# Transformer block with indexed sparse attention, gated convolution and PEER experts

A Trainium2 kernel in Tile, and a series of changes to it. Each change is traced through the code, then its result is given.

Phase one modulates and normalises the input, projects it, runs indexer top-64 attention and a gated convolution side by side, and adds the output projection to the residual xs. Most weights arrive as [128, D] blocks through `load` on the sync queue; most of these blocks are split by ScalarE and VectorE into a high and a low part and feed three matmuls per product in `mm3`. The generators indexer, knorm, qnorm, attend and conv_out are advanced one step at a time by `work` and `step`, so their instructions interleave with the projection matmuls. Phase two retrieves 16 experts per head and evaluates all 128 expert blocks densely, weighting them through B0 and B1. Reads, writes and slot reuse are ordered by semaphores derived from the order in which the code accesses each tile.

## The inputs

The reference program's inputs, by name, type and shape:

~~~text
x: float32 [1, 256, 1024]
c: float32 [1, 1024]
norm1_w: float32 [1024]
norm2_w: float32 [1024]
w_ada: float32 [1024, 6144]
b_ada: float32 [6144]
w_in: float32 [1024, 3656]
q_norm_w: float32 [64]
k_norm_w: float32 [64]
conv_w: float32 [3, 512]
conv_b: float32 [512]
attn_out_norm_w: float32 [512]
conv_out_norm_w: float32 [512]
w_out: float32 [1024, 1024]
peer_wq: float32 [1024, 2048]
peer_subkeys: float32 [8, 2, 128, 128]
peer_u: float32 [16384, 1024]
peer_v: float32 [16384, 1024]
~~~

## The kernel

This version passes the check below.

~~~python
from contextlib import ExitStack
import numpy as np
import concourse.bass as bass
import concourse.tile as tile
from concourse import mybir
F32 = mybir.dt.float32
F32R = mybir.dt.float32r
I32 = mybir.dt.int32
U32 = mybir.dt.uint32
AF = mybir.ActivationFunctionType
OP = mybir.AluOpType
AX = mybir.AxisListType
PSUM = bass.MemoryType.PSUM
D = 1024
L = 256
KD = D // 128
NT = L // 128
H = 8
HD = 64
EPS = 1e-6
NEG = -3.4028234663852886e38
HID = -1.0e30
IDX_TOPK = 64
IDX_SCALE = (64 ** -0.5) * (8 ** -0.5)
ATT_SCALE = HD ** -0.5
NJ = 128
PAIRS = [16 // (a + 1) for a in range(16)]
NC2 = sum(PAIRS)
GT = 4
AHEAD = 2
NF = 8
FULL = (6, 9, 12, 15, 20)
ADA_AFTER = {4: 2, **{n: 1 for n in range(23) if n != 4}}
MIX = [("c", 0), ("c", 1), ("c", 2), ("v", 0), ("v", 1), ("c", 3)]
STARTS = (0, 6, 7)
LATE = 6
PACE = {}
WARM = (20, 18)
BUDGET1 = 1.4
BUDGET = 1.38
J0 = 64
def layout(a):
    o = {}
    o["x"] = a["x"][0]
    o["ct"] = a["c"][0].reshape(KD, 128).T
    o["c_row"] = a["c"].reshape(1, D)
    w_ada = a["w_ada"].reshape(KD, 128, 6, D)
    o["w_gate"] = w_ada.transpose(2, 0, 1, 3)[[2, 5]]
    w_mod = a["w_ada"].reshape(D, 6, KD, 128).transpose(1, 2, 3, 0)
    o["w_mod"] = w_mod[[1, 0, 4, 3]]
    b_ada = a["b_ada"].reshape(6, D)
    o["b_gate"] = b_ada[[2, 5]]
    cols = [b_ada[1], b_ada[0], b_ada[4], b_ada[3], a["norm1_w"], a["norm2_w"]]
    o["cols"] = np.stack(cols).reshape(6, KD, 128).transpose(2, 0, 1)
    w = a["w_in"].reshape(KD, 128, -1)
    q, k, v, cb, cc, cx, iq = (w[:, :, i * 512:(i + 1) * 512] for i in range(7))
    ik = w[:, :, 3584:3648]
    iw = w[:, :, 3648:3656]
    def stat(z):
        n = z.shape[2] // 128
        return z.reshape(KD, 128, n, 128).transpose(2, 1, 0, 3)
    first = np.concatenate([stat(np.concatenate([ik] + [iw] * 8, axis=2)), stat(iq), stat(q)])
    o["w_first"] = first[:NF].transpose(2, 1, 0, 3)
    o["w_q3"] = first[NF:]
    o["w_c"] = np.stack([stat(cc), stat(cx), stat(cb)], axis=1)
    kv = np.stack([k, v])
    o["w_kv"] = kv.reshape(2, 2, 4, 128, 2, 256).transpose(0, 4, 1, 3, 2, 5)
    o["aow"] = a["attn_out_norm_w"].reshape(1, 512)
    o["qk_w"] = np.stack([np.tile(a["q_norm_w"], 2), np.tile(a["k_norm_w"], 2)], axis=1)
    o["conv"] = np.stack([a["conv_w"][0], a["conv_w"][1], a["conv_w"][2], a["conv_b"],
                          a["conv_out_norm_w"]]).reshape(5, 4, 128).transpose(2, 1, 0)
    o["w_out"] = a["w_out"].reshape(KD, 128, D)
    o["wq"] = stat(a["peer_wq"].reshape(KD, 128, 2048))
    o["sk"] = a["peer_subkeys"].reshape(16, 128, 128).transpose(2, 0, 1)
    o["pu"] = a["peer_u"].reshape(128, 128, KD, 128).transpose(1, 3, 2, 0)
    o["pv"] = a["peer_v"].reshape(128, 128, D).transpose(1, 0, 2)
    return {n: np.ascontiguousarray(z) for n, z in o.items()}
def flat(ap):
    return ap.rearrange("p a b -> p (a b)")
def body(tc, i, out):
    nc = tc.nc
    ctx = ExitStack()
    def pool(name, bufs=1, **kw):
        return ctx.enter_context(tc.tile_pool(name=name, bufs=bufs, **kw))
    keep = pool("keep")
    raws = pool("raws", 3)
    his = pool("his", 3)
    los = pool("los", 3)
    p_acc = pool("p_acc", 4, space=PSUM)
    p_mm = pool("p_mm", 2, space=PSUM)
    p_g = pool("p_g", 2, space=PSUM)
    raw_pools = [raws]
    turn = [0]
    count = [-1]
    def load(src):
        turn[0] += 1
        raw = raw_pools[turn[0] % len(raw_pools)].tile([128, D], F32, name="raw")
        nc.sync.dma_start(out=raw, in_=src)
        return raw
    def split(hi, lo, src):
        nc.scalar.copy(hi, src)
        nc.vector.tensor_tensor(lo, src, hi.bitcast(F32), op=OP.subtract)
    def mm3(ps, a, b, first, last):
        nc.tensor.matmul(ps, a[0], b[0], start=first, stop=False)
        nc.tensor.matmul(ps, a[0], b[1], start=False, stop=False)
        nc.tensor.matmul(ps, a[1], b[0], start=False, stop=last)
    def warm(n):
        ps = p_g.tile([128, 128], F32, name="pg")
        for _ in range(n):
            nc.tensor.matmul(ps, ones, ones, start=True, stop=True)
    queue = []
    loaded = []
    ahead = []
    def pump(depth):
        while queue and len(loaded) < depth:
            src, use = queue.pop(0)
            loaded.append((load(src), use))
    def advance():
        pump(1)
        raw, use = loaded.pop(0)
        if use is not None:
            use(raw)
            return
        count[0] += 1
        if count[0] in FULL:
            ahead.append((raw,))
            return
        hi = his.tile([128, D], F32R, name="hi")
        lo = los.tile([128, D], F32R, name="lo")
        split(hi, lo, raw)
        ahead.append((hi, lo))
    def fill(n=AHEAD, depth=1):
        while (queue or loaded) and len(ahead) < n:
            pump(depth)
            advance()
        pump(depth)
    def take():
        fill(1)
        return ahead.pop(0)
    ct = keep.tile([128, KD], F32, name="ct")
    nc.sync.dma_start(out=ct, in_=i["ct"])
    ones = keep.tile([128, 128], F32, name="ones")
    nc.vector.memset(ones, 1.0)
    iota = keep.tile([128, 128], F32, name="iota")
    nc.gpsimd.iota(iota, pattern=[[1, 128]], base=0, channel_multiplier=0,
                   allow_small_or_imprecise_dtypes=True)
    ident = keep.tile([128, 128], F32, name="ident")
    nc.gpsimd.affine_select(out=ident, in_=ones, pattern=[[-1, 128]], compare_op=OP.is_equal,
                            fill=0.0, base=0, channel_multiplier=1)
    eps = keep.tile([128, 1], F32, name="eps")
    nc.vector.memset(eps, EPS)
    sc = keep.tile([128, KD], F32, name="sc")
    xs = keep.tile([128, NT, D], F32, name="xs")
    gate2 = keep.tile([128, D], F32, name="gate2")
    h2h = keep.tile([128, KD, L], F32R, name="h2h")
    h2l = keep.tile([128, KD, L], F32R, name="h2l")
    p1 = ExitStack()
    p1.enter_context(tc.manual_schedule())
    def pool1(name, bufs=1, **kw):
        return p1.enter_context(tc.tile_pool(name=name, bufs=bufs, **kw))
    raws1 = pool1("raws1", 3)
    a1 = pool1("a1")
    wk = pool1("wk", 2)
    w1 = pool1("w1")
    raw_pools.append(raws1)
    def rstd(dst, ssq, n):
        nc.scalar.activation(out=dst, in_=ssq, func=AF.Sqrt, scale=1.0 / n, bias=eps)
        nc.vector.reciprocal(dst, dst)
    cr = a1.tile([128, D], F32, name="cr")
    nc.sync.dma_start(out=cr, in_=i["c_row"].broadcast_to([128, D]))
    nc.scalar.activation(out=cr, in_=cr, func=AF.Silu)
    nc.scalar.activation(out=sc, in_=ct, func=AF.Silu)
    for tb in range(NT):
        nc.sync.dma_start(out=xs[:, tb], in_=i["x"][tb * 128:(tb + 1) * 128])
    cols = a1.tile([128, 6, KD], F32, name="cols")
    nc.gpsimd.dma_start(out=cols, in_=i["cols"])
    gate1 = a1.tile([128, D], F32, name="gate1")
    nc.gpsimd.memset(gate1, 0.0)
    nc.gpsimd.dma_start(out=gate1[0:1], in_=i["b_gate"][0:1])
    qkw2 = a1.tile([128, 2], F32, name="qkw2")
    nc.gpsimd.dma_start(out=qkw2, in_=i["qk_w"])
    cw = a1.tile([128, 4, 5], F32, name="cw")
    nc.gpsimd.dma_start(out=cw, in_=i["conv"])
    aow = a1.tile([128, 512], F32, name="aow")
    nc.gpsimd.dma_start(out=aow, in_=i["aow"].broadcast_to([128, 512]))
    mc = a1.tile([128, 4, KD], F32, name="mc")
    def mod_col(m, k):
        def use(raw):
            nc.vector.tensor_tensor_reduce(out=raw, in0=raw, in1=cr, scale=1.0, scalar=0.0,
                                           op0=OP.mult, op1=OP.add, accum_out=mc[:, m, k:k + 1])
        return use
    def add_row(acc, k):
        def use(raw):
            nc.vector.scalar_tensor_tensor(acc, raw, sc[:, k:k + 1], acc, op0=OP.mult, op1=OP.add)
        return use
    def ready_cols(m, s):
        nc.vector.scalar_tensor_tensor(mc[:, m, s], mc[:, m, s], 1.0, cols[:, m, s], op0=OP.add, op1=OP.add)
        nc.vector.tensor_tensor(mc[:, m, s], mc[:, m, s], cols[:, 4 + m // 2, s], op=OP.mult)
        nc.vector.tensor_tensor(mc[:, m + 1, s], mc[:, m + 1, s], cols[:, m + 1, s], op=OP.add)
    side = []
    xr = a1.tile([128, NT], F32, name="xr")
    ss2 = a1.tile([128, NT, 2], F32, name="ss2")
    h1 = [a1.tile([128, KD, L], F32R, name=n) for n in ("h1h", "h1l")]
    hT = a1.tile([128, KD, L], F32, name="hT")
    def normed(tb):
        nc.vector.tensor_tensor(xr[:, tb:tb + 1], ss2[:, tb, 0:1], ss2[:, tb, 1:2], op=OP.add)
        rstd(xr[:, tb:tb + 1], xr[:, tb:tb + 1], D)
        dg = wk.tile([128, 128], F32, name="dg")
        nc.vector.tensor_scalar(dg, ident, xr[:, tb:tb + 1], None, op0=OP.mult)
        return dg
    def sumsq(tb, g):
        s = slice(g * 512, (g + 1) * 512)
        jk = wk.tile([128, 512], F32, name="jk")
        nc.scalar.activation(out=jk, in_=xs[:, tb, s], func=AF.Square, accum_out=ss2[:, tb, g:g + 1])
    def transposed(pt, tb, g, dg):
        for k in range(4):
            c = (g * 4 + k) * 128
            nc.tensor.matmul(pt[:, k], xs[:, tb, c:c + 128], dg, start=True, stop=True)
    pf = [p_acc.tile([128, 2, L], F32, name="acc") for _ in range(NF // 2)]
    def low(k):
        nc.vector.tensor_tensor(h1[1][:, k], hT[:, k], h1[0][:, k].bitcast(F32), op=OP.subtract)
    def chunk(k):
        def use(raw):
            ready_cols(0, slice(k, k + 1))
            v = hT[:, k]
            nc.scalar.activation(out=v, in_=v, func=AF.Identity, scale=mc[:, 0, k:k + 1], bias=mc[:, 1, k:k + 1])
            nc.scalar.copy(h1[0][:, k], v)
            for n in range(NF):
                nc.tensor.matmul(pf[n // 2][:, n % 2], raw[:, n * 128:n * 128 + 128], v,
                                 start=k == 0 and n % 2 == 0, stop=k == KD - 1 and n % 2 == 1)
            if k:
                low(k - 1)
        return use
    W = [(i["w_kv"][0, u, kh].rearrange("p k c -> p (k c)"), None) for u in range(2) for kh in range(2)]
    W += [(i["w_q3"][0].rearrange("p k c -> p (k c)"), None)]
    for z, n in MIX:
        if z == "c":
            W += [(i["w_c"][n, z].rearrange("p k c -> p (k c)"), None) for z in range(3)]
        else:
            W += [(i["w_kv"][1, n, kh].rearrange("p k c -> p (k c)"), None) for kh in range(2)]
    W += [(i["w_out"][n], None) for n in range(KD)]
    W += [(i["wq"][hp].rearrange("p k c -> p (k c)"), None) for hp in range(16)]
    W += [(i["pu"][j].rearrange("p k c -> p (k c)"), None) for j in range(NJ)]
    ada = [(i["w_gate"][0, k], add_row(gate1, k)) for k in range(KD)]
    ada += [(i["w_mod"][m, k], mod_col(m, k)) for m in (2, 3) for k in range(KD)]
    for k in range(KD):
        queue.append((i["w_mod"][0, k], mod_col(0, k)))
        queue.append((i["w_mod"][1, k], mod_col(1, k)))
        queue.append((i["w_first"][k].rearrange("p n c -> p (n c)"), chunk(k)))
    for n, w in enumerate(W):
        queue.append(w)
        for _ in range(ADA_AFTER.get(n, 0)):
            queue.append(ada.pop(0))
    assert not ada
    for j in range(NJ):
        if j >= 16 and j % 8 == 0 and j < 80:
            k = (j - 16) // 8
            queue.append((i["w_gate"][1, k], add_row(gate2, k)))
        queue.append((i["pv"][j], None))
    pump(6)
    for tb in range(NT):
        for g in range(2):
            sumsq(tb, g)
    advance()
    dgs = [normed(tb) for tb in range(NT)]
    for tb in range(NT):
        for g in range(2):
            pt = p_mm.tile([128, 4, 128], F32, name="mm")
            transposed(pt, tb, g, dgs[tb])
            nc.scalar.copy(hT[:, g * 4:g * 4 + 4, tb * 128:tb * 128 + 128], pt)
    for n in range(1, 3 * KD):
        pump(6)
        advance()
    low(KD - 1)
    fill(AHEAD, 6)
    wa = pool1("wa", 2)
    a2 = pool1("a2")
    iqT = a1.tile([128, 4, L], F32, name="iqT")
    ikT = a1.tile([128, L], F32, name="ikT")
    iwT = a1.tile([128, L], F32, name="iwT")
    iwt = a1.tile([128, NT, 8], F32, name="iwt")
    kn = a1.tile([128, NT, 512], F32, name="kn")
    vt = a1.tile([128, NT, 512], F32, name="vt")
    kT = a1.tile([128, 4, L], F32, name="kT")
    qT = a1.tile([128, 4, L], F32, name="qT")
    ssk = a1.tile([128, NT, H], F32, name="ssk")
    rk = a1.tile([128, NT, H], F32, name="rk")
    rq = a1.tile([128, NT, H], F32, name="rq")
    qkw = a1.tile([128, 1], F32, name="qkw")
    nc.vector.tensor_scalar(qkw, qkw2[:, 0:1], qkw2[:, 1:2], ATT_SCALE, op0=OP.mult, op1=OP.mult)
    blk = a1.tile([128, 2], F32, name="blk")
    nc.vector.memset(blk, 0.0)
    nc.vector.memset(blk[0:64, 0:1], 1.0)
    nc.vector.memset(blk[64:128, 1:2], 1.0)
    ymh = a1.tile([128, KD, L], F32R, name="ymh")
    yml = a1.tile([128, KD, L], F32R, name="yml")
    yc = a1.tile([128, 4, L], F32, name="yc")
    rc = a1.tile([128, L], F32, name="rc")
    ysq = kn.rearrange("p t (n c) -> p (t n) c", c=L)
    SS = [128 * (tb + 1) for tb in range(NT)]
    TS = [slice(tb * 128, tb * 128 + 128) for tb in range(NT)]
    isc = [a1.tile([128, SS[tb]], F32, name=f"isc{tb}") for tb in range(NT)]
    mb = [a1.tile([128, SS[tb]], F32, name=f"mb{tb}") for tb in range(NT)]
    state = {}
    done = set()
    def four(k):
        pp = (p_g, p_mm)[(k // 2) % 2]
        return pp, ("pg", "mm")[(k // 2) % 2]
    def indexer():
        ps = p_mm.tile([128, NT, 8], F32, name="mm")
        for tb in range(NT):
            nc.tensor.matmul(ps[:, tb], iwT[64:72, TS[tb]], ident[64:72, 64:72], start=True, stop=True)
        nc.vector.tensor_scalar(iwt, ps, IDX_SCALE, None, op0=OP.mult)
        yield 1
        prev = []
        for hp in range(5):
            cur = []
            if hp < 4:
                n = 0
                for h in (2 * hp, 2 * hp + 1):
                    for tb in range(NT):
                        p = slice((h % 2) * 64, (h % 2) * 64 + 64)
                        pp, tag = four(n)
                        n += 1
                        sp = pp.tile([128, SS[tb]], F32, name=tag)
                        nc.tensor.matmul(sp, iqT[p, hp, TS[tb]], ikT[p, :SS[tb]], start=True, stop=True)
                        cur.append((h, tb, sp))
            nxt = []
            for h, tb, sp in cur:
                rl = wk.tile([128, SS[tb]], F32, name=f"rl{tb}")
                nc.scalar.activation(out=rl, in_=sp, func=AF.Relu)
                nxt.append((h, tb, rl))
            for h, tb, rl in prev:
                if h == 0:
                    nc.vector.tensor_scalar(isc[tb], rl, iwt[:, tb, h:h + 1], None, op0=OP.mult)
                else:
                    nc.vector.scalar_tensor_tensor(isc[tb], rl, iwt[:, tb, h:h + 1], isc[tb],
                                                   op0=OP.mult, op1=OP.add)
            prev = nxt
            yield 1
        for tb in range(NT):
            nc.gpsimd.affine_select(out=isc[tb], in_=isc[tb], pattern=[[-1, SS[tb]]], compare_op=OP.is_ge,
                                    fill=NEG, base=tb * 128, channel_multiplier=1)
        yield 1
        mx = [a1.tile([128, 8], F32, name=f"mx{tb}") for tb in range(NT)]
        work = [a1.tile([128, SS[tb]], F32, name=f"work{tb}") for tb in range(NT)]
        cur = isc
        for r in range(IDX_TOPK // 8):
            for tb in range(NT):
                nc.vector.max(out=mx[tb], in_=cur[tb])
            for tb in range(NT):
                nc.vector.match_replace(out=work[tb], in_to_replace=mx[tb], in_values=cur[tb], imm_value=NEG)
            cur = work
            if r % 3:
                yield 1
        for tb in range(NT):
            nc.vector.tensor_tensor(mb[tb], work[tb], isc[tb], op=OP.is_equal)
        for tb in range(NT):
            nc.vector.tensor_scalar(mb[tb], mb[tb], HID, None, op0=OP.mult)
        state["mask"] = True
        yield 1
    def knorm():
        rstd(rk, ssk, HD)
        for tb in range(NT):
            kv = kn[:, tb].rearrange("p (h d) -> p h d", d=64)
            nc.vector.tensor_tensor(kv, kv, rk[:, tb, :, None].to_broadcast([128, H, HD]), op=OP.mult)
        yield 1
        for tb in range(NT):
            pt = p_mm.tile([128, 4, 128], F32, name="mm")
            for n in range(4):
                nc.tensor.transpose(pt[:, n], kn[:, tb, n * 128:n * 128 + 128], ident)
            nc.scalar.activation(out=kT[:, :, TS[tb]], in_=pt, func=AF.Copy, scale=qkw)
        state["k"] = True
        yield 1
    sq4 = vt.rearrange("p t (n c) -> p (t n) c", c=L)
    def qnorm():
        pq = p_mm.tile([128, NT, H], F32, name="mm")
        for n in range(4):
            for tb in range(NT):
                nc.tensor.matmul(pq[:, tb, 2 * n:2 * n + 2], sq4[:, n, TS[tb]], blk, start=True, stop=True)
        rstd(rq, pq, HD)
        yield 1
    mxs = a1.tile([128, NT, H], F32, name="mxs")
    rs = a1.tile([128, NT, H], F32, name="rs")
    ssa = a1.tile([128, NT], F32, name="ssa")
    ra = a1.tile([128, NT], F32, name="ra")
    nm = a1.tile([128, NT, H], F32, name="nm")
    yas = {}
    def attend(tb):
        S, t = SS[tb], TS[tb]
        ml = a2.tile([128, H, S], F32, name=f"ml{tb}")
        for g in range(2):
            for n in range(4):
                h = g * 4 + n
                p = slice((h % 2) * 64, (h % 2) * 64 + 64)
                pp, tag = four(n)
                sp = pp.tile([128, S], F32, name=tag)
                nc.tensor.matmul(sp, qT[p, h // 2, t], kT[p, h // 2, :S], start=True, stop=True)
                nc.vector.tensor_tensor_reduce(out=ml[:, h], in0=sp, in1=mb[tb], scale=1.0, scalar=NEG,
                                               op0=OP.add, op1=OP.max, accum_out=mxs[:, tb, h:h + 1])
            yield 1
        nc.vector.scalar_tensor_tensor(nm[:, tb], mxs[:, tb], -1.0, rq[:, tb], op0=OP.mult, op1=OP.mult)
        for h in range(H):
            nc.scalar.activation(out=ml[:, h], in_=ml[:, h], func=AF.Exp, scale=rq[:, tb, h:h + 1],
                                 bias=nm[:, tb, h:h + 1], accum_out=rs[:, tb, h:h + 1])
            if h % 2:
                yield 1
        nc.vector.reciprocal(rs[:, tb], rs[:, tb])
        pts = []
        for g in range(2):
            for sb in range(tb + 1):
                pt = p_mm.tile([128, 4, 128], F32, name="mm")
                for n in range(4):
                    nc.tensor.transpose(pt[:, n], ml[:, g * 4 + n, sb * 128:sb * 128 + 128], ident)
                sT = wa.tile([128, 4, 128], F32, name=f"sT{tb}{sb}")
                nc.scalar.copy(sT, pt)
                pts.append(sT)
            yield 1
        while not state.get("v"):
            yield 1
        po = p_g.tile([128, H, HD], F32, name="pg")
        for h in range(H):
            for sb in range(tb + 1):
                nc.tensor.matmul(po[:, h], pts[(h // 4) * (tb + 1) + sb][:, h % 4],
                                 vt[:, sb, h * 64:h * 64 + 64], start=sb == 0, stop=sb == tb)
        ya = wa.tile([128, H, HD], F32, name="ya")
        nc.vector.tensor_tensor(ya, po, rs[:, tb, :, None].to_broadcast([128, H, HD]), op=OP.mult)
        yield 1
        sq = wk.tile([128, 512], F32, name="sq")
        nc.scalar.activation(out=sq, in_=flat(ya), func=AF.Square, accum_out=ssa[:, tb:tb + 1])
        yas[tb] = ya
        yield 1
    def attend_out():
        rstd(ra, ssa, 512)
        for tb in range(NT):
            nc.vector.scalar_tensor_tensor(flat(yas[tb]), flat(yas[tb]), ra[:, tb:tb + 1], aow,
                                           op0=OP.mult, op1=OP.mult)
        yield 1
        for tb in range(NT):
            pt = p_mm.tile([128, 4, 128], F32, name="mm")
            for n in range(4):
                nc.tensor.transpose(pt[:, n], flat(yas[tb])[:, n * 128:n * 128 + 128], ident)
            split(ymh[:, 0:4, TS[tb]], yml[:, 0:4, TS[tb]], pt)
        done.add(0)
        yield 1
    def conv_out():
        pss = p_mm.tile([128, L], F32, name="mm")
        for n in range(4):
            nc.tensor.matmul(pss, ones, ysq[:, n], start=n == 0, stop=n == 3)
        yield 1
        nc.scalar.activation(out=rc, in_=pss, func=AF.Sqrt, scale=1.0 / 512, bias=eps)
        nc.vector.reciprocal(rc, rc)
        yield 1
        for n in range(4):
            y = yc[:, n]
            nc.vector.tensor_tensor(y, y, rc, op=OP.mult)
            nc.scalar.activation(out=ymh[:, 4 + n], in_=y, func=AF.Copy, scale=cw[:, n, 4:5])
            if n % 2:
                yield 1
        for n in range(4):
            nc.vector.scalar_tensor_tensor(yml[:, 4 + n], yc[:, n], cw[:, n, 4:5], ymh[:, 4 + n].bitcast(F32),
                                           op0=OP.mult, op1=OP.subtract)
        done.add(1)
        yield 1
    def ev_copy(dst):
        def f(ps):
            nc.scalar.copy(dst, ps[0])
        return f
    def ev_ik(ps):
        nc.scalar.copy(ikT[0:64], ps[0][0:64])
        nc.scalar.copy(ikT[64:128], ps[0][0:64])
        nc.scalar.copy(iwT[64:72], ps[0][64:72])
    def ev_k(u):
        def f(ps):
            for tb in range(NT):
                dst = kn[:, tb, u * 256:u * 256 + 256]
                nc.scalar.copy(dst, ps[tb])
                sq = wk.tile([128, 4, 64], F32, name="sq")
                nc.scalar.activation(out=flat(sq), in_=dst, func=AF.Square)
                nc.vector.tensor_reduce(out=ssk[:, tb, u * 4:u * 4 + 4], in_=sq, axis=AX.X, op=OP.add)
        return f
    def ev_v(u):
        def f(ps):
            for tb in range(NT):
                nc.scalar.copy(vt[:, tb, u * 256:u * 256 + 256], ps[tb])
            state["v"] = u == 1
        return f
    def ev_q(n):
        def f(ps):
            nc.scalar.copy(qT[:, n], ps[0])
            nc.scalar.activation(out=sq4[:, n], in_=ps[0], func=AF.Square)
        return f
    def ev_cc(n):
        def f(ps):
            state["cc"] = wk.tile([128, L], F32, name="cc")
            nc.scalar.copy(state["cc"], ps[0])
            state["up"] = wk.tile([128, L + 2], F32, name="up")
            nc.gpsimd.memset(state["up"][:, 0:2], 0.0)
        return f
    def ev_cx(n):
        def f(ps):
            up = state["up"]
            nc.vector.tensor_tensor(up[:, 2:], ps[0], state["cc"], op=OP.mult)
            y = yc[:, n]
            nc.vector.tensor_scalar(y, up[:, 0:L], cw[:, n, 0:1], cw[:, n, 3:4], op0=OP.mult, op1=OP.add)
            for j in range(1, 3):
                nc.vector.scalar_tensor_tensor(y, up[:, j:j + L], cw[:, n, j:j + 1], y, op0=OP.mult, op1=OP.add)
        return f
    def ev_cb(n):
        def f(ps):
            y = yc[:, n]
            nc.vector.tensor_tensor(y, ps[0], y, op=OP.mult)
            nc.scalar.activation(out=ysq[:, n], in_=y, func=AF.Square)
        return f
    def mm_T(ps, w, half):
        for k in range(half * 4, half * 4 + 4):
            s = slice(k * 128, k * 128 + 128)
            if len(w) == 1:
                nc.tensor.matmul(ps[0], w[0][:, s], hT[:, k], start=k == 0, stop=k == KD - 1)
                continue
            mm3(ps[0], (w[0][:, s], w[1][:, s]), (h1[0][:, k], h1[1][:, k]), k == 0, k == KD - 1)
    def mm_kv(kh):
        def f(ps, w, half):
            for k4 in range(half * 2, half * 2 + 2):
                k = kh * 4 + k4
                s = slice(k4 * 256, k4 * 256 + 256)
                for tb in range(NT):
                    if len(w) == 1:
                        nc.tensor.matmul(ps[tb], hT[:, k, TS[tb]], w[0][:, s], start=k == 0, stop=k == KD - 1)
                        continue
                    mm3(ps[tb], (h1[0][:, k, TS[tb]], h1[1][:, k, TS[tb]]), (w[0][:, s], w[1][:, s]),
                        k == 0, k == KD - 1)
        return f
    evs = [ev_ik] + [ev_copy(iqT[:, n]) for n in range(4)] + [ev_q(n) for n in range(NF - 5)]
    for n in range(NF):
        evs[n]([pf[n // 2][:, n % 2]])
    jobs = []
    for u in range(2):
        jobs += [(mm_kv(0), 2, None), (mm_kv(1), 0, ev_k(u))]
    jobs += [(mm_T, 1, ev_q(n)) for n in range(NF - 5, 4)]
    for z, n in MIX:
        if z == "c":
            jobs += [(mm_T, 1, ev_cc(n)), (mm_T, 1, ev_cx(n)), (mm_T, 1, ev_cb(n))]
        else:
            jobs += [(mm_kv(0), 2, None), (mm_kv(1), 0, ev_v(n))]
    starts = dict(zip(STARTS, (indexer(), knorm(), qnorm())))
    pend = None
    ps = None
    mid = None
    late = {}
    def step(tb):
        if tb in late and next(late[tb], 0) == 0:
            late.pop(tb)
    def work(times=1):
        if len(yas) == NT and not late:
            side.append(attend_out())
            yas[NT] = None
        for z in list(side):
            for _ in range(times):
                if next(z, 0) == 0:
                    side.remove(z)
                    break
    for n, (mm, banks, ev) in enumerate(jobs):
        if n in starts:
            side.append(starts[n])
        if n >= LATE and state.get("k") and state.pop("mask", False):
            late[0], late[1] = attend(0), attend(1)
        w = take()
        fill(AHEAD, 6)
        if banks:
            ps = [p_acc.tile([128, 256], F32, name="acc") for _ in range(banks)]
        mm(ps, w, 0)
        step(0)
        mm(ps, w, 1)
        if pend is not None:
            pend()
        pend = (lambda ev=ev, ps=ps: ev(ps)) if ev is not None else None
        step(1)
        work(PACE.get(n, 1))
    pend()
    side.append(conv_out())
    def row_done(acc):
        for n in range(2):
            s = slice(n * 512, (n + 1) * 512)
            ps = p_mm.tile([128, 512], F32, name="mm")
            nc.tensor.matmul(ps, ones, acc[:, s], start=True, stop=True)
            nc.scalar.copy(acc[:, s], ps)
    po = [[p_acc.tile([128, 512], F32, name="acc") for _ in range(2)] for _ in range(NT)]
    def out_proj(n, tb, w, ds=(0, 1)):
        k = n
        t = TS[tb]
        for d in ds:
            s = slice(d * 512, d * 512 + 512)
            mm3(po[tb][d], (ymh[:, k, t], yml[:, k, t]), (w[0][:, s], w[1][:, s]), n == 0, n == KD - 1)
    ws = {}
    for n in range(KD):
        ws[n] = take()
        fill(min(AHEAD, KD - 1 - n), 6)
        while n // 4 not in done:
            for tb in range(NT):
                step(tb)
            work()
        if n < KD - 2:
            for tb in range(NT):
                out_proj(n, tb, ws[n])
                step(tb)
        if n == 0:
            row_done(gate1)
        work()
    def after(tb):
        for d in range(2):
            s = slice(d * 512, d * 512 + 512)
            tmp = wa.tile([128, 512], F32, name="tmp", tag="ya")
            nc.vector.tensor_tensor(tmp, po[tb][d], gate1[:, s], op=OP.mult)
            nc.vector.tensor_tensor(xs[:, tb, s], xs[:, tb, s], tmp, op=OP.add)
            sumsq(tb, d)
    while side:
        work()
    ready_cols(2, slice(0, KD))
    nc.gpsimd.memset(gate2, 0.0)
    nc.gpsimd.dma_start(out=gate2[0:1], in_=i["b_gate"][1:2])
    def second(tb, dg):
        vs = []
        pts = []
        for g in range(2):
            pt = (p_mm, p_g)[g].tile([128, 4, 128], F32, name=("mm", "pg")[g])
            transposed(pt, tb, g, dg)
            pts.append(pt)
        for g in (1, 0):
            v = wa.tile([128, 4, 128], F32, name="v", tag="sT00")
            for z in range(4):
                k = g * 4 + z
                if g:
                    nc.scalar.activation(out=v[:, z], in_=pts[g][:, z], func=AF.Identity,
                                         scale=mc[:, 2, k:k + 1], bias=mc[:, 3, k:k + 1])
                else:
                    nc.vector.tensor_scalar(v[:, z], pts[g][:, z], mc[:, 2, k:k + 1], mc[:, 3, k:k + 1],
                                            op0=OP.mult, op1=OP.add)
            vs.append((g, v))
        yield 1
        for g, v in reversed(vs):
            s = (slice(None), slice(g * 4, g * 4 + 4), TS[tb])
            split(h2h[s], h2l[s], v)
        yield 1
    for tb in range(NT):
        for d in range(2):
            for n in range(KD - 2, KD):
                out_proj(n, tb, ws[n], (d,))
        after(tb)
        if tb == 0:
            gens = [second(0, normed(0))]
    next(gens[0])
    warm(WARM[0])
    gens.append(second(1, normed(1)))
    next(gens[0])
    next(gens[1])
    warm(WARM[1])
    next(gens[1])
    raw_pools.pop()
    fill(AHEAD)
    p1.close()
    B0 = pool("B0").tile([128, NJ // 2, L], F32, name="B0")
    tr = pool("tr")
    gw = pool("gw", 2)
    Ti = tr.tile([128, L], F32, name="Ti")
    Tj = tr.tile([128, L], F32, name="Tj")
    Tg = tr.tile([128, L], F32, name="Tg")
    p2 = ExitStack()
    r1 = p2.enter_context(tc.tile_pool(name="r1", bufs=1))
    r2 = p2.enter_context(tc.tile_pool(name="r2", bufs=2))
    def retrieve():
        skT = r1.tile([128, 16, 128], F32, name="skT")
        nc.scalar.dma_start(out=skT, in_=i["sk"])
        v16 = [r1.tile([128, 16, 16], F32, name=f"v16{tb}") for tb in range(NT)]
        x16 = [r1.tile([128, 16, 16], U32, name=f"x16{tb}") for tb in range(NT)]
        def top16(items, tag):
            ws = []
            for c, v, x in items:
                nc.vector.max(out=v[:, 0:8], in_=c)
            yield 0.4
            for c, v, x in items:
                nc.vector.max_index(out=x[:, 0:8], in_max=v[:, 0:8], in_values=c)
            yield 0.4
            for n, (c, v, x) in enumerate(items):
                w = r2.tile([128, c.shape[-1]], F32, name=f"{tag}{n}")
                nc.vector.match_replace(out=w, in_to_replace=v[:, 0:8], in_values=c, imm_value=NEG)
                ws.append(w)
            yield 0.4
            for w, (c, v, x) in zip(ws, items):
                nc.vector.max(out=v[:, 8:16], in_=w)
            yield 0.4
            for w, (c, v, x) in zip(ws, items):
                nc.vector.max_index(out=x[:, 8:16], in_max=v[:, 8:16], in_values=w)
            yield 0.4
        def stage1(hp, sg):
            return top16([(sg[:, tb], v16[tb][:, hp], x16[tb][:, hp]) for tb in range(NT)], "wv")
        def ready():
            while todo:
                yield from stage1(*todo.pop(0))
        def scores(hp, pqT):
            ps = p_acc.tile([128, NT, 128], F32, name="acc")
            for tb in range(NT):
                nc.tensor.matmul(ps[:, tb], pqT[:, tb * 128:tb * 128 + 128], skT[:, hp], start=True, stop=True)
            sg = r2.tile([128, NT, 128], F32, name="sg", bufs=10)
            nc.scalar.copy(sg, ps)
            todo.append((hp, sg))
        todo = []
        prev = None
        cur = iter(())
        left = 0.0
        for hp in range(16):
            w = take()
            fill()
            ps = p_mm.tile([128, L], F32, name="mm")
            for k in range(KD):
                s = slice(k * 128, k * 128 + 128)
                mm3(ps, (w[0][:, s], w[1][:, s]), (h2h[:, k], h2l[:, k]), k == 0, k == KD - 1)
                if k == 6 and prev is not None:
                    scores(hp - 1, prev)
            prev = r2.tile([128, L], F32, name="pqT")
            nc.scalar.copy(prev, ps)
            if hp > 2:
                left += BUDGET1
            while left > 0:
                z = next(cur, None)
                if z is None:
                    if not todo:
                        break
                    cur = stage1(*todo.pop(0))
                else:
                    left -= z
        scores(15, prev)
        yield 0
        yield from cur
        yield from ready()
        TB = range(NT)
        vv = [v16[tb].rearrange("p (h z) k -> p h z k", z=2) for tb in TB]
        xf = [r1.tile([128, 16, 16], F32, name=f"xf{tb}") for tb in TB]
        xv = [z.rearrange("p (h z) k -> p h z k", z=2) for z in xf]
        for tb in TB:
            nc.vector.tensor_copy(xf[tb], x16[tb])
        for tb in TB:
            nc.vector.tensor_scalar(xv[tb][:, :, 0], xv[tb][:, :, 0], 128.0, None, op0=OP.mult)
        yield 1.2
        cv = [r1.tile([128, H, NC2], F32, name=f"cv{tb}") for tb in TB]
        ce = [r1.tile([128, H, NC2], F32, name=f"ce{tb}") for tb in TB]
        o = 0
        a = 0
        while a < 16:
            nb = PAIRS[a]
            na = 1
            while a + na < 16 and PAIRS[a + na] == nb:
                na += 1
            for tb in TB:
                for c, s in ((cv[tb], vv[tb]), (ce[tb], xv[tb])):
                    dst = c[:, :, o:o + na * nb]
                    if nb == 1:
                        in0 = s[:, :, 0, a:a + na]
                        in1 = s[:, :, 1, 0:1].to_broadcast([128, H, na])
                    elif na == 1:
                        in0 = s[:, :, 0, a:a + 1].to_broadcast([128, H, nb])
                        in1 = s[:, :, 1, 0:nb]
                    else:
                        dst = dst.rearrange("p h (a b) -> p h a b", b=nb)
                        in0 = s[:, :, 0, a:a + na, None].to_broadcast([128, H, na, nb])
                        in1 = s[:, :, 1, None, 0:nb].to_broadcast([128, H, na, nb])
                    nc.vector.tensor_tensor(dst, in0, in1, op=OP.add)
            o += na * nb
            a += na
            yield 0.5
        tv = [r1.tile([128, H, 16], F32, name=f"tv{tb}") for tb in TB]
        tx = [r1.tile([128, H, 16], U32, name=f"tx{tb}") for tb in TB]
        for h in range(H):
            yield from top16([(cv[tb][:, h], tv[tb][:, h], tx[tb][:, h]) for tb in TB], "wc")
        tf = [r1.tile([128, H, 16], F32, name=f"tf{tb}") for tb in TB]
        gg = [r1.tile([128, H, 16], F32, name=f"gg{tb}") for tb in TB]
        gs = [r1.tile([128, H], F32, name=f"gs{tb}") for tb in TB]
        ef = [r1.tile([128, H, 16], F32, name=f"ef{tb}") for tb in TB]
        for tb in TB:
            nc.vector.tensor_copy(tf[tb], tx[tb])
            nc.vector.tensor_tensor(gg[tb], tv[tb], tv[tb][:, :, 0:1].to_broadcast([128, H, 16]), op=OP.subtract)
            nc.scalar.activation(out=flat(gg[tb]), in_=flat(gg[tb]), func=AF.Exp)
        yield 0.6
        for tb in TB:
            for h in range(H):
                for k in range(16):
                    ju = r2.tile([128, NC2], F32, name="ju")
                    nc.vector.scalar_tensor_tensor(ju, iota[:, :NC2], tf[tb][:, h, k:k + 1], ce[tb][:, h],
                                                   op0=OP.is_equal, op1=OP.mult,
                                                   accum_out=ef[tb][:, h, k:k + 1])
                    if k % 2:
                        yield 0.37
            nc.vector.tensor_reduce(out=gs[tb], in_=gg[tb], axis=AX.X, op=OP.add)
            nc.vector.reciprocal(gs[tb], gs[tb])
            nc.vector.tensor_tensor(gg[tb], gg[tb], gs[tb][:, :, None].to_broadcast([128, H, 16]), op=OP.mult)
            ei = r1.tile([128, 128], I32, name="ei")
            nc.vector.tensor_copy(ei, flat(ef[tb]))
            yield 0.8
            ih = r1.tile([128, 128], I32, name="ih")
            nc.vector.tensor_scalar(ih, ei, 7, None, op0=OP.arith_shift_right)
            nc.vector.tensor_scalar(ei, ei, 127, None, op0=OP.bitwise_and)
            fi = r1.tile([128, 2, 128], F32, name="fi")
            nc.vector.tensor_copy(fi[:, 0], ih)
            nc.vector.tensor_copy(fi[:, 1], ei)
            pt = p_acc.tile([128, 3, 128], F32, name="acc")
            nc.tensor.transpose(pt[:, 0], fi[:, 0], ident)
            nc.tensor.transpose(pt[:, 1], fi[:, 1], ident)
            nc.tensor.transpose(pt[:, 2], flat(gg[tb]), ident)
            t = slice(tb * 128, tb * 128 + 128)
            nc.scalar.mul(Ti[:, t], pt[:, 0], -1.0)
            nc.scalar.copy(Tj[:, t], pt[:, 1])
            nc.scalar.copy(Tg[:, t], pt[:, 2])
            yield 0.6
    B1 = None
    def Bj(j):
        return B0[:, j] if j < NJ // 2 else B1[:, j - NJ // 2]
    def u_tile(j, done):
        w = take()
        fill()
        ps = p_mm.tile([128, L], F32, name="mm")
        for k in range(KD):
            s = slice(k * 128, k * 128 + 128)
            mm3(ps, (w[0][:, s], w[1][:, s]), (h2h[:, k], h2l[:, k]), k == 0, k == KD - 1)
        b = Bj(j)
        if done < L:
            nc.scalar.activation(out=b[:, done:], in_=ps[:, done:], func=AF.Gelu_apprx_tanh)
        if done > 0:
            ge = gw.tile([128, L], F32, name="ge")
            nc.scalar.activation(out=ge[:, :done], in_=ps[:, :done], func=AF.Gelu_apprx_tanh)
            nc.vector.tensor_tensor(b[:, :done], b[:, :done], ge[:, :done], op=OP.mult)
    def g_tile(g, j):
        ps = p_g.tile([128, GT, 128], F32, name="pg")
        oi = gw.tile([128, GT, 128], F32, name="oi")
        oj = gw.tile([128, GT, 128], F32, name="oj")
        for n in range(GT):
            t = g * GT + n
            nc.scalar.activation(out=oi[:, n], in_=iota, func=AF.Square, bias=Ti[:, t:t + 1])
            nc.vector.tensor_scalar(oj[:, n], iota, Tj[:, t:t + 1], Tg[:, t:t + 1],
                                    op0=OP.is_equal, op1=OP.mult)
        nc.scalar.activation(out=oi, in_=oi, func=AF.Relu, scale=-4.0, bias=1.0)
        for n in range(GT):
            nc.tensor.matmul(ps[:, n], oi[:, n], oj[:, n], start=True, stop=True)
        t = slice(g * GT, g * GT + GT)
        hb = NJ // 2
        pv = ps.rearrange("p t j -> p j t")
        for B, j0 in ((B0, 0), (B1, hb)):
            m = min(max(j - j0, 0), hb)
            if m:
                nc.vector.tensor_tensor(B[:, :m, t], pv[:, j0:j0 + m], B[:, :m, t], op=OP.mult)
            if m < hb:
                nc.scalar.copy(B[:, m:, t], pv[:, j0 + m:j0 + hb])
    order = ExitStack()
    order.enter_context(tc.manual_schedule(engines={mybir.EngineType.DVE}))
    gen = retrieve()
    next(gen)
    left = 0.0
    for j in range(J0):
        u_tile(j, 0)
        left += BUDGET
        while left > 0:
            left -= next(gen, 99.0)
    for _ in gen:
        pass
    p2.close()
    order.close()
    B1 = pool("B1").tile([128, NJ // 2, L], F32, name="B1")
    for s in range(NJ - J0):
        g = s
        if g < L // GT:
            g_tile(g, J0 + s)
        u_tile(J0 + s, min(GT * (g + 1), L))
    po = [[p_acc.tile([128, 512], F32, name="acc") for _ in range(2)] for _ in range(NT)]
    def v_tile(j, tb, d, wh, wl, v, c=slice(0, 512)):
        t = slice(tb * 128, tb * 128 + 128)
        s = slice(d * 512 + c.start, d * 512 + c.stop)
        mm3(po[tb][d][:, c], (wh[:, t], wl[:, t]), (v[0][:, s], v[1][:, s]), j == 0, j == NJ - 1)
    def finish(tb, d, c):
        s = slice(d * 512 + c.start, d * 512 + c.stop)
        tmp = raws.tile([128, D], F32, name="raw")[:, c]
        nc.vector.tensor_tensor(tmp, po[tb][d][:, c], gate2[:, s], op=OP.mult)
        nc.vector.tensor_tensor(tmp, xs[:, tb, s], tmp, op=OP.add)
        nc.sync.dma_start(out=out[tb * 128:tb * 128 + 128, s], in_=tmp)
    last = []
    for j in range(NJ):
        v = take()
        fill(min(AHEAD, NJ - 1 - j))
        wh = gw.tile([128, L], F32R, name="wh", tag="oi")
        wl = gw.tile([128, L], F32R, name="wl", tag="oj")
        split(wh, wl, Bj(j))
        if j >= NJ - 2:
            last.append((j, wh, wl, v))
            continue
        for tb in range(NT):
            for d in range(2):
                v_tile(j, tb, d, wh, wl, v)
        if j == 96:
            row_done(gate2)
    for tb in range(NT):
        for d in range(2):
            parts = 1
            for n in range(parts):
                c = slice(n * 512 // parts, (n + 1) * 512 // parts)
                for j, wh, wl, v in last:
                    v_tile(j, tb, d, wh, wl, v, c)
                finish(tb, d, c)
    ctx.close()
def kernel(**inputs):
    import concourse.bacc as bacc
    from concourse.bass_utils import run_bass_kernel_spmd
    nc = bacc.Bacc("TRN2", target_bir_lowering=False, num_devices=1)
    arrays, ins = {}, {}
    for name, a in layout({n: np.asarray(z) for n, z in inputs.items()}).items():
        arrays[f"in_{name}_dram"] = a
        ins[name] = nc.dram_tensor(f"in_{name}_dram", a.shape, mybir.dt.from_np(a.dtype),
                                   kind="ExternalInput").ap()
    out = nc.dram_tensor("out_0_dram", (L, D), F32, kind="ExternalOutput").ap()
    with tile.TileContext(nc) as tc:
        body(tc, ins, out)
    r = run_bass_kernel_spmd(nc, [arrays], core_ids=[0])
    return r.results[0]["out_0_dram"].reshape(1, L, D)
~~~

## The check

Each version is built for the chip and then run in the instruction-level simulator with its race detector on. The run must end, and the outputs must be finite and agree with the reference within bounds. A version can fail by a data race (a PSUM bank conflict among them), a semaphore race, a deadlock, NaN or inf, wrong values, a read of memory that it has not written, or a refusal by the build. The simulator fills memory that was never written with NaN and refuses most reads of bytes that still belong to an earlier tile. Tile gives a tile its slot at its first write; tiles of one tag take their slots in the order in which the code first writes them, while other ready work may be reordered; a deadlock over slots is found when the kernel is built.

## Change 1, to the kernel above

~~~diff
--- before.py
+++ after.py
@@ -29,9 +29,10 @@
 GT = 4
 AHEAD = 2
 NF = 8
-FULL = (6, 9, 12, 15, 20)
-ADA_AFTER = {4: 2, **{n: 1 for n in range(23) if n != 4}}
-MIX = [("c", 0), ("c", 1), ("c", 2), ("v", 0), ("v", 1), ("c", 3)]
+FULL = (6, 8, 10, 12, 14, 16)
+KO = (4, 5, 6, 7, 0, 1, 2, 3)
+ADA_AFTER = {n: 1 for n in range(2, 26)}
+MIX = [("c", 0), ("c", 1), ("c", 2), ("c", 3), ("v", 0), ("v", 1)]
 STARTS = (0, 6, 7)
 LATE = 6
 PACE = {}
@@ -161,17 +162,22 @@
     raws1 = pool1("raws1", 3)
     a1 = pool1("a1")
     wk = pool1("wk", 2)
-    w1 = pool1("w1")
-    raw_pools.append(raws1)
+    p0 = ExitStack()
+    raws0 = p0.enter_context(tc.tile_pool(name="raws0", bufs=3))
+    raw_pools += [raws1, raws0]
     def rstd(dst, ssq, n):
         nc.scalar.activation(out=dst, in_=ssq, func=AF.Sqrt, scale=1.0 / n, bias=eps)
         nc.vector.reciprocal(dst, dst)
     cr = a1.tile([128, D], F32, name="cr")
-    nc.sync.dma_start(out=cr, in_=i["c_row"].broadcast_to([128, D]))
-    nc.scalar.activation(out=cr, in_=cr, func=AF.Silu)
-    nc.scalar.activation(out=sc, in_=ct, func=AF.Silu)
+    nc.scalar.dma_start(out=cr[0:1], in_=i["c_row"])
     for tb in range(NT):
         nc.sync.dma_start(out=xs[:, tb], in_=i["x"][tb * 128:(tb + 1) * 128])
+    nc.scalar.activation(out=sc, in_=ct, func=AF.Silu)
+    crs = [p_g.tile([128, 512], F32, name="pg") for _ in range(2)]
+    for g in range(2):
+        nc.tensor.matmul(crs[g], ones[0:1], cr[0:1, g * 512:g * 512 + 512], start=True, stop=True)
+    for g in range(2):
+        nc.scalar.activation(out=cr[:, g * 512:g * 512 + 512], in_=crs[g], func=AF.Silu)
     cols = a1.tile([128, 6, KD], F32, name="cols")
     nc.gpsimd.dma_start(out=cols, in_=i["cols"])
     gate1 = a1.tile([128, D], F32, name="gate1")
@@ -204,6 +210,8 @@
     hT = a1.tile([128, KD, L], F32, name="hT")
     def normed(tb):
         nc.vector.tensor_tensor(xr[:, tb:tb + 1], ss2[:, tb, 0:1], ss2[:, tb, 1:2], op=OP.add)
+        return diagonal(tb)
+    def diagonal(tb):
         rstd(xr[:, tb:tb + 1], xr[:, tb:tb + 1], D)
         dg = wk.tile([128, 128], F32, name="dg")
         nc.vector.tensor_scalar(dg, ident, xr[:, tb:tb + 1], None, op0=OP.mult)
@@ -238,7 +246,7 @@
             W += [(i["w_c"][n, z].rearrange("p k c -> p (k c)"), None) for z in range(3)]
         else:
             W += [(i["w_kv"][1, n, kh].rearrange("p k c -> p (k c)"), None) for kh in range(2)]
-    W += [(i["w_out"][n], None) for n in range(KD)]
+    W += [(i["w_out"][k], None) for k in KO]
     W += [(i["wq"][hp].rearrange("p k c -> p (k c)"), None) for hp in range(16)]
     W += [(i["pu"][j].rearrange("p k c -> p (k c)"), None) for j in range(NJ)]
     ada = [(i["w_gate"][0, k], add_row(gate1, k)) for k in range(KD)]
@@ -257,20 +265,25 @@
             k = (j - 16) // 8
             queue.append((i["w_gate"][1, k], add_row(gate2, k)))
         queue.append((i["pv"][j], None))
-    pump(6)
+    pump(9)
+    dgs = []
+    for tb in range(NT):
+        jk = flat(hT[:, 4 * tb:4 * tb + 4])
+        nc.vector.tensor_tensor_reduce(out=jk, in0=xs[:, tb], in1=xs[:, tb], scale=1.0, scalar=0.0,
+                                       op0=OP.mult, op1=OP.add, accum_out=xr[:, tb:tb + 1])
+        dgs.append(diagonal(tb))
     for tb in range(NT):
         for g in range(2):
-            sumsq(tb, g)
-    advance()
-    dgs = [normed(tb) for tb in range(NT)]
-    for tb in range(NT):
-        for g in range(2):
-            pt = p_mm.tile([128, 4, 128], F32, name="mm")
+            pp, tag = ((p_mm, "mm"), (p_g, "pg"))[tb]
+            pt = pp.tile([128, 4, 128], F32, name=tag)
             transposed(pt, tb, g, dgs[tb])
             nc.scalar.copy(hT[:, g * 4:g * 4 + 4, tb * 128:tb * 128 + 128], pt)
-    for n in range(1, 3 * KD):
-        pump(6)
+    for n in range(3 * KD):
+        pump(9 if n < 2 * KD else 6)
         advance()
+        if n == 2 * KD:
+            raw_pools.pop()
+    p0.close()
     low(KD - 1)
     fill(AHEAD, 6)
     wa = pool1("wa", 2)
@@ -575,10 +588,11 @@
         if pend is not None:
             pend()
         pend = (lambda ev=ev, ps=ps: ev(ps)) if ev is not None else None
+        if n == 4 + 3 * 4 + 2:
+            side.append(conv_out())
         step(1)
         work(PACE.get(n, 1))
     pend()
-    side.append(conv_out())
     def row_done(acc):
         for n in range(2):
             s = slice(n * 512, (n + 1) * 512)
@@ -587,7 +601,7 @@
             nc.scalar.copy(acc[:, s], ps)
     po = [[p_acc.tile([128, 512], F32, name="acc") for _ in range(2)] for _ in range(NT)]
     def out_proj(n, tb, w, ds=(0, 1)):
-        k = n
+        k = KO[n]
         t = TS[tb]
         for d in ds:
             s = slice(d * 512, d * 512 + 512)
@@ -596,7 +610,7 @@
     for n in range(KD):
         ws[n] = take()
         fill(min(AHEAD, KD - 1 - n), 6)
-        while n // 4 not in done:
+        while KO[n] // 4 not in done:
             for tb in range(NT):
                 step(tb)
             work()
~~~

This change adds a temporary raws0 pool for the opening loads, builds cr by matmul, reorders MIX, w_out (KO), FULL and ADA_AFTER, and starts conv_out within the jobs loop. Two things are to be checked: whether every raws0 tile has had its last read before p0.close() frees it, and whether conv_out is queued only once all four ysq and yc slices are written.

`load` raises `turn` and then picks `turn[0] % len(raw_pools)` from `[raws, raws1, raws0]`, so loads 2, 5, ..., 23 go to raws0; these are the eight `w_mod[1, k]` blocks. `pump(9)` makes nine loads and trips 1 to 15 add one each, 24 in all. In trip 16 eight are pending, `pump(6)` adds none, and `raw_pools.pop()` drops raws0, so load 25 in trip 19 chooses between two pools. Load 23 is consumed by `advance()` in trip 22, and `p0.close()` stands after trip 23. Every raws0 tile has had its last read by then.

Jobs 0 to 3 are K, 4 is q, 5 to 16 the convolution, 17 to 20 V. Evacuations run one trip late through `pend`, so `ev_cb(3)` of job 16 writes `yc[:, 3]` and `ysq[:, 3]` in trip 17, and the append comes at 18. ysq shares kn's bytes; knorm reads kn last in trip 7, before `ev_cb(0)` in trip 8.

`W`, out_proj and the wait all index through `KO`, so block and chunk stay paired.

Verdict: it passes the check.

Result: the version passed the check.

## Change 2, on top of change 1

~~~diff
--- before.py
+++ after.py
@@ -29,9 +29,9 @@
 GT = 4
 AHEAD = 2
 NF = 8
-FULL = (6, 8, 10, 12, 14, 16)
+FULL = (6, 9, 12, 15)
 KO = (4, 5, 6, 7, 0, 1, 2, 3)
-ADA_AFTER = {n: 1 for n in range(2, 26)}
+ADA_AFTER = {4: 2, **{n: 1 for n in range(23) if n != 4}}
 MIX = [("c", 0), ("c", 1), ("c", 2), ("c", 3), ("v", 0), ("v", 1)]
 STARTS = (0, 6, 7)
 LATE = 6
@@ -195,6 +195,16 @@
             nc.vector.tensor_tensor_reduce(out=raw, in0=raw, in1=cr, scale=1.0, scalar=0.0,
                                            op0=OP.mult, op1=OP.add, accum_out=mc[:, m, k:k + 1])
         return use
+    def mod_col_late(m, k):
+        def use(raw):
+            nc.gpsimd.tensor_tensor(raw, raw, cr, op=OP.mult)
+            nc.scalar.activation(out=raw, in_=raw, func=AF.Copy, accum_out=mc[:, m, k:k + 1])
+        return use
+    def add_row_late(acc, k):
+        def use(raw):
+            nc.gpsimd.tensor_scalar(raw, raw, sc[:, k:k + 1], None, op0=OP.mult)
+            nc.gpsimd.tensor_tensor(acc, acc, raw, op=OP.add)
+        return use
     def add_row(acc, k):
         def use(raw):
             nc.vector.scalar_tensor_tensor(acc, raw, sc[:, k:k + 1], acc, op0=OP.mult, op1=OP.add)
@@ -249,8 +259,8 @@
     W += [(i["w_out"][k], None) for k in KO]
     W += [(i["wq"][hp].rearrange("p k c -> p (k c)"), None) for hp in range(16)]
     W += [(i["pu"][j].rearrange("p k c -> p (k c)"), None) for j in range(NJ)]
-    ada = [(i["w_gate"][0, k], add_row(gate1, k)) for k in range(KD)]
-    ada += [(i["w_mod"][m, k], mod_col(m, k)) for m in (2, 3) for k in range(KD)]
+    ada = [(i["w_gate"][0, k], add_row_late(gate1, k)) for k in range(KD)]
+    ada += [(i["w_mod"][m, k], mod_col_late(m, k)) for m in (2, 3) for k in range(KD)]
     for k in range(KD):
         queue.append((i["w_mod"][0, k], mod_col(0, k)))
         queue.append((i["w_mod"][1, k], mod_col(1, k)))
~~~

This change moves the gate1 and later mc accumulations to GpSimd and ScalarE through add_row_late and mod_col_late, and resets FULL and ADA_AFTER. Two things are to be checked: whether gate1 and mc[:, 2:4] are complete before row_done(gate1) and ready_cols(2, ...) use them, and whether each raw slot is reloaded only after the in-place GpSimd and ScalarE work on it has ended.

`ADA_AFTER` places 24 entries behind W0 to W22, two of them behind W4. The eight gate1 entries follow W0 to W6, and W21 is the first w_out block, so the take at projection step 0 has passed them all before `row_done(gate1)`. The sixteen mc entries follow W7 to W22; the last stands before W23, the block of step 2, and `ready_cols(2, slice(0, KD))` comes after all eight takes. The matmul in row_done waits on GpSimd's last add to gate1, and VectorE waits on ScalarE's `accum_out`. Product by cr followed by a Copy with a row sum is the sum that mod_col forms. Both places of use find complete values.

A raw tile in `add_row_late` is last read by GpSimd's `nc.gpsimd.tensor_tensor(acc, acc, raw, op=OP.add)`; in `mod_col_late` it is last touched by ScalarE's activation, which waits for the GpSimd product. The next load into that slot is the new tile's first write, and a slot is released only after every accessor of the old tile. GpSimd's operands raw, cr, sc and gate1 all lie in SBUF, so no access is barred to it.

Verdict: it passes the check.

Result: the version passed the check.

## Change 3, on top of change 2

~~~diff
--- before.py
+++ after.py
@@ -228,7 +228,7 @@
         return dg
     def sumsq(tb, g):
         s = slice(g * 512, (g + 1) * 512)
-        jk = wk.tile([128, 512], F32, name="jk")
+        jk = wk.tile([128, D], F32, name="jk")[:, s]
         nc.scalar.activation(out=jk, in_=xs[:, tb, s], func=AF.Square, accum_out=ss2[:, tb, g:g + 1])
     def transposed(pt, tb, g, dg):
         for k in range(4):
@@ -278,7 +278,7 @@
     pump(9)
     dgs = []
     for tb in range(NT):
-        jk = flat(hT[:, 4 * tb:4 * tb + 4])
+        jk = wk.tile([128, D], F32, name="jk")
         nc.vector.tensor_tensor_reduce(out=jk, in0=xs[:, tb], in1=xs[:, tb], scale=1.0, scalar=0.0,
                                        op0=OP.mult, op1=OP.add, accum_out=xr[:, tb:tb + 1])
         dgs.append(diagonal(tb))
~~~

This change widens sumsq's jk tile to D columns, of which it writes a slice, and gives the opening sum of squares a jk tile from wk instead of part of hT. Two things are to be checked: whether wk with two D-wide jk slots fits in SBUF beside all pools open at the same time, and whether no instruction reads the jk columns that sumsq leaves unwritten.

wk keeps two slots per tag, and the tag jk grows from 2048 to 4096 bytes per partition. With dg 512, rl0 512, rl1 1024, sq 2048, cc 1024 and up 1056 (1032 rounded up to 32 bytes), one set is 10272 bytes and wk takes 20544.

When a2 is placed, p0 is closed, but these stay open beside wk: keep 30304, raws, his and los 36864, raws1 12288, a1 84608 and wa 16384. The sum with wk is 200992. The Trainium skill's page "SBUF — State Buffer" gives 224 KiB less 16 KiB of descriptor scratch, about 208 KiB or 212992 bytes, so at most some 12000 remain. a2 holds ml0 of 4096 and ml1 of 8192 bytes, 12288 together. It does not fit; the extra 4096 bytes of jk use up the room that the version it starts from left.

jk is named only as `out=` in sumsq and in the opening reduction. What is read afterwards is `ss2` and `xr`, so the unwritten columns reach no instruction. That place holds, but the pool a2 has no room.

Verdict: the build refuses it.

Result: the version was refused by the build.

~~~text
ValueError: Not enough space for pool "a2" with 12 kb per partition, max_allocated=0 in MemoryType.SB. There was 11.5625 kb per partition left
  Pool allocated at kernel.py:161
  line 942, in kernel: body(tc, ins, out)
  line 930, in body: ctx.close()
~~~

## Change 4, on top of change 1

~~~diff
--- before.py
+++ after.py
@@ -601,7 +601,7 @@
             nc.scalar.copy(acc[:, s], ps)
     po = [[p_acc.tile([128, 512], F32, name="acc") for _ in range(2)] for _ in range(NT)]
     def out_proj(n, tb, w, ds=(0, 1)):
-        k = KO[n]
+        k = n
         t = TS[tb]
         for d in ds:
             s = slice(d * 512, d * 512 + 512)
@@ -610,7 +610,7 @@
     for n in range(KD):
         ws[n] = take()
         fill(min(AHEAD, KD - 1 - n), 6)
-        while KO[n] // 4 not in done:
+        while n // 4 not in done:
             for tb in range(NT):
                 step(tb)
             work()
~~~

This change makes out_proj index ymh and yml by n, and makes the wait before it test n // 4, where both used KO[n]. Two things are to be checked: whether the done entry awaited covers the ymh and yml chunk that out_proj reads, and whether that chunk is the one belonging to the w_out block which take() returns at step n.

attend_out writes `ymh[:, 0:4]` and `yml[:, 0:4]` and ends with `done.add(0)`; conv_out writes chunks 4 to 7 and ends with `done.add(1)`. out_proj now reads chunk n after the wait on `n // 4`: steps 0 to 3 wait for entry 0, steps 4 to 7 for entry 1. The wait keeps calling `step` and `work`, which advance both attends, queue attend_out and finish it. Every chunk is complete when it is read, so the first place holds.

The weights still enter by `W += [(i["w_out"][k], None) for k in KO]` with `KO = (4, 5, 6, 7, 0, 1, 2, 3)`. The queue is first in, first out, so `ws[n]` is block `KO[n]`, while out_proj multiplies it with chunk n. At n = 0 attention features 0 to 127 meet w_out rows 512 to 639, which belong to the convolution; at n = 4 convolution chunk 4 meets rows 0 to 127.

All eight pairs are off by four blocks. The shapes agree and the start and stop flags still fall on n = 0 and n = 7, so po accumulates a wrong projection, and `after` adds it to xs.

Verdict: it gives wrong values.

Result: the version gave wrong values.

~~~text
output 0 (1, 256, 1024): relative error 1.396e+00 (under 2e-2 is asked for); farthest at (0, 157, 277): -73.49795532226562 for 51.0006217956543
~~~
